# A change to a kernel

A Trainium2 kernel in raw Bass. Each change is traced through the code before it is run; then its result is given, and at the end why.

## The inputs

From the reference program:

~~~python
D_MODEL = 1024
BATCH = 1
SEQ = 512
DEPTH = 2
F32 = jnp.float32
N_MIXERS = 4
N_META = 16
EXPAND = 2
D_INNER = EXPAND * D_MODEL
RMS_EPS = 1e-6
LN_EPS = 1e-5
ROPE_THETA = 10000.0
Q_BLOCK = 128
HY_SHORT = 3
HY_EMB = 33
HY_BANDS = (HY_EMB - 1) // 2
HY_HIDDEN = 64
HY_SHORT_DECAY_PCT = 0.3
HY_LONG_DECAY_PCT = 1.5
HY_DECAY_TARGET = 1e-2
HY_FILTER_EPS = 1e-6
DA_HEAD_DIM = 64
DA_V_DIM = 2 * DA_HEAD_DIM
DA_HEADS = D_INNER // DA_V_DIM
DA_QK = DA_HEADS * 2 * DA_HEAD_DIM
DA_NORM_EPS = 1e-5
GDN_HEAD_DIM = 128
GDN_V_HEADS = D_INNER // GDN_HEAD_DIM
GDN_K_HEADS = GDN_V_HEADS // 2
GDN_QK = GDN_K_HEADS * GDN_HEAD_DIM
GDN_SHORT = 3
GDN_CHUNK = 64
CF_WIDTH = 31
N_A = (DEPTH + 3) // N_MIXERS
N_B = (DEPTH + 2) // N_MIXERS
N_C = (DEPTH + 1) // N_MIXERS
N_D = DEPTH // N_MIXERS
DEPTH_2 = 1
HEAD_DIM = 64
NEG_INF = -1e30
Q_BLOCK_2 = 64
A_HEADS = 8
IDX_HEADS = 8
IDX_DIM = 32
DSA_TOPK_MAX = 256
B_HEADS = 8
B_KV_HEADS = 2
B_GROUP = B_HEADS // B_KV_HEADS
CMP_LEN = 32
def setup_inputs(seed=0):
    out = dict(first_inputs(seed))
    for name, value in second_inputs(seed + 1).items():
        if name != "x":
            out[name + "_2"] = value
    return out
def setup_inputs(seed=0):
    import zlib
    import numpy as np
    out = dict(_drawn_inputs(seed))
    spreads = {}
    factors = {'hy_f_b1': 8.0,
     'hy_f_b2': 6.544,
     'hy_f_b3': 5.294,
     'hy_f_freq': 6.596,
     'da_subln': 3.635,
     'norm_mix_2': 4.785,
     'pe_k_2': 8.0,
     'w1_k_2': 2.672,
     'w2_k_2': 2.895,
     'pe_v_2': 3.696,
     'norm_ffn_2': 2.826,
     'b_group_2': 5.207,
     'b_expert_2': 6.355,
     'norm_final_2': 2.825}
    for name, (base, spread) in spreads.items():
        noise = np.random.default_rng([zlib.crc32(name.encode()), seed]).standard_normal(out[name].shape)
        drawn = base * np.exp(spread * noise) if base else spread * noise
        out[name] = jnp.asarray(drawn.astype(out[name].dtype))
    for name, factor in factors.items():
        out[name] = (out[name] * factor).astype(out[name].dtype)
    return out
~~~

## The kernel

This version passes the check below. Parts that the changes do not touch are left out, as marked.

~~~python
import math
import numpy as np
import concourse.bass as bass
from concourse import mybir
from contextlib import ExitStack
F32 = mybir.dt.float32
F32R = mybir.dt.float32r
I32 = mybir.dt.int32
U32 = mybir.dt.uint32
ALU = mybir.AluOpType
ACT = mybir.ActivationFunctionType
AX = mybir.AxisListType
T = 528
L = 512
NM = 16
D = 1024
# ... lines 17 to 24 left out
LAM_INIT = 0.8 - 0.6 * math.exp(-0.3)
# ... lines 26 to 30 left out
        self.handles, self.counts, self.table = {}, {}, {}
    def mark(self, name, *event):
        return self.step(name, event, 1)
    def land(self, name, *event):
        return self.step(name, event, 16)
    def step(self, name, event, by):
        self.counts[name] = self.counts.get(name, 0) + by
        self.table[name, event] = self.counts[name]
# ... lines 39 to 46 left out
    def wait_ge(self, name, *event):
        self.until(name, self.signals.reached(name, event))
    def own(self, name):
        self.until(name, self.signals.counts.get(name, 0))
# ... lines 51 to 55 left out
    def then_inc(self, handle, by):
        return self
# ... lines 58 to 63 left out
def mm3(e, out, l, r, start, stop):
    e.matmul(out, lhsT=l[0], rhs=r[0], start=start, stop=False)
    e.matmul(out, lhsT=l[0], rhs=r[1], start=False, stop=False)
    return e.matmul(out, lhsT=l[1], rhs=r[0], start=False, stop=stop)
def hi_part(e, hi, src, scale=1.0):
    return e.activation(hi, src, ACT.Copy, bias=0.0, scale=scale)
def lo_part(e, lo, src, hi):
    return e.tensor_tensor(lo, src, hi.bitcast(F32), ALU.subtract)
def act(e, out, in_, func, bias=0.0, scale=1.0, accum=None):
    return e.activation(out, in_, func, bias=bias, scale=scale, accum_out=accum)
def ts(e, out, a, s1, s2, op0, op1=None):
    if op1 is None:
        return e.tensor_scalar(out, a, s1, None, op0)
    return e.tensor_scalar(out, a, s1, s2, op0, op1)
def halves(x):
    return x.rearrange("p (a b) -> p a b", a=2)
# ... lines 80 to 86 left out
def build(nc, stack, I, C, out):
    S = Signals()
    mark, land = S.mark, S.land
    def sb(name, shape, dt, at):
        return nc.alloc_sbuf_tensor_at(name, shape, dt, offset=at, align_bytes=16)
    def wk(w, cols):
        return w.rearrange("(k p) c -> p k c", p=128)[:, :, cols[0]:cols[1]]
    chunks, first = [], {}
    def plan(name, *aps):
        first[name] = len(chunks)
# ... lines 97 to 163 left out
    NR, NS = 3, 2
# ... lines 165 to 174 left out
    def lo_by(i):
        pool = i in even_slots if i >= EX else i % 3 == 0
        return ("w.lo.pool", i) if pool and not gathered(i) else ("w.lo.vec", i)
    def raw_of(i):
        k, c, _ = chunks[i]
        x = raw[i % NR] if i < EX else ex_raw[(i - EX) % ER]
        return x[:, 0:k * c]
    def landing(i):
# ... lines 183 to 191 stand in the diff
    def each_chunk(engine, last):
        while upcoming[engine] <= min(last, len(chunks) - 1):
            upcoming[engine] += 1
            yield upcoming[engine] - 1
    def raw_free(w, i):
        if i >= EX + ER:
            w.wait_ge(*lo_by(i - ER))
        elif i >= EX + NR:
            mix_over(w)
        elif i >= NR:
            w.wait_ge(*lo_by(i - NR))
    def sync_weights(e, w, last):
        for i in each_chunk("sync", last):
            if gathered(i):
                continue
            raw_free(w, i)
            k, c, pieces = chunks[i]
            dst = raw_of(i).rearrange("p (k c) -> p k c", k=k)
            for where, src in pieces:
                e.dma_start(where(dst), src).then_inc(*land(landing(i), i))
# ... lines 212 to 220 left out
    def scalar_weights(e, w, last):
        for i in each_chunk("scalar", last):
            w.wait_ge(landing(i), i)
            if i >= EX + ES:
                w.wait_ge("w.done", i - ES)
            elif i == EX + 3:
# ... lines 227 to 234 stand in the diff
            if lo_by(i)[0] == f"w.lo.{engine}":
                w.wait_ge("w.hi", i)
                hi, lo = split_of(i)
                lo_part(e, lo, raw_of(i), hi).then_inc(*mark(*lo_by(i)))
    at = RING + 8192 * 7
    HN = at
    hn_h, hn_l = (sb(n, [128, 8, T], F32R, HN + 16896 * i) for i, n in enumerate(("hn_h", "hn_l")))
    at += 2 * 16896
    HT = at
    hT = sb("hT", [128, 8, T], F32, at)
    at += 16896
    ident = sb("ident", [128, 128], F32, at)
    ones = sb("ones", [128, 128], F32, at + 512)
    identr = sb("identr", [128, 128], F32R, at + 1024)
    VECN = 400
    vec = sb("vec", [128, VECN], F32, at + 1536)
    at = (at + 1536 + 4 * VECN + 24 + 31) // 32 * 32
    SQ = at
    sq = [sb(f"sq{i}", [128, T], F32, at + 2112 * i) for i in range(2)]
    at += 4224
    FREE = at
    ps = stack.enter_context(nc.psum_tensor("ps", [128, 8, 512], F32))
    bank = [ps[:, i, :] for i in range(8)]
    pairs = [ps[:, 2 * i:2 * i + 2, :] for i in range(4)]
    eps6, eps5 = vec[:, 396:397], vec[:, 397:398]
# ... lines 260 to 266 left out
    col, V, VPLACE = 0, {}, []
# ... lines 268 to 270 left out
        V[name] = vec[:, col:col + n]
# ... lines 272 to 321 left out
            e.tensor_copy(vec[:, 128 * b:128 * b + n], bank[b][:, 0:n]).then_inc(*mark("in.vec", "vec", b))
# ... lines 323 to 330 left out
    def scalar_rstd(e, w, x, src, n, width, eps, r, banks, ready):
        for k in range(width):
            ready(w, k)
            if k >= 2:
                w.wait_ge(f"{x}.pe", "sq", k - 2)
            act(e, sq[k % 2][:, 0:n], src(k), ACT.Square).then_inc(*mark(f"{x}.act", "sq", k))
        w.wait_ge("in.pool", "eps")
        w.wait_ge(f"{x}.pe", "sq", width - 1)
        half = n // 2 if n > 512 else n
        for i in range(n // half):
            act(e, r[:, half * i:half * i + half], banks[i][:, 0:half], ACT.Sqrt, bias=eps,
                scale=1.0 / (128 * width)).then_inc(*mark(f"{x}.act", "sqrt"))
    def tensor_rstd(e, w, x, n, width, banks):
        half = n // 2 if n > 512 else n
        w.wait_ge("in.pool", "ones")
        for k in range(width):
            w.wait_ge(f"{x}.act", "sq", k)
            for i in range(n // half):
                t = e.matmul(banks[i][:, 0:half], lhsT=ones[:], rhs=sq[k % 2][:, half * i:half * i + half],
                             start=(k == 0), stop=(k == width - 1))
            t.then_inc(*mark(f"{x}.pe", "sq", k))
    def vector_rstd(e, w, x, r):
        w.wait_ge(f"{x}.act", "sqrt")
        e.reciprocal(r, r).then_inc(*mark(f"{x}.vec", "r"))
        w.wait_ge(f"{x}.vec", "r")
    def scalar_norm(e, w, x, n, tmp):
        for k in range(8):
            w.wait_ge(f"{x}.vec", "scaled", k)
            hi_part(e, hn_h[:, k, 0:n], tmp[k % 2][:, 0:n]).then_inc(*mark(f"{x}.act", "hi", k))
    def vector_norm(e, w, x, src, g, n, tmp, r):
        for k in range(8):
            if k >= 2:
                w.wait_ge(f"{x}.act", "hi", k - 2)
                normed(w, x, k - 2)
            e.scalar_tensor_tensor(tmp[k % 2][:, 0:n], src(k), g[:, k:k + 1], r[:, 0:n], ALU.mult,
                                   ALU.mult).then_inc(*mark(f"{x}.vec", "scaled", k))
            if k % 2:
                w.wait_ge(f"{x}.act", "hi", k)
                lo_part(e, hn_l[:, k, 0:n], tmp[1][:, 0:n], hn_h[:, k, 0:n]).then_inc(*mark(f"{x}.vec", "lo", k))
    def gpsimd_norm(e, w, x, n, tmp):
        for k in range(0, 8, 2):
            w.wait_ge(f"{x}.act", "hi", k)
            lo_part(e, hn_l[:, k, 0:n], tmp[0][:, 0:n], hn_h[:, k, 0:n]).then_inc(*mark(f"{x}.pool", "lo", k))
    def normed(w, x, k):
        w.wait_ge(f"{x}.vec" if k % 2 else f"{x}.pool", "lo", k)
    def vector_post(e, w, x, y, g, n, r):
        for k in range(8):
            e.scalar_tensor_tensor(y[:, k, :], y[:, k, :], g[:, k:k + 1], r[:, 0:n], ALU.mult,
                                   ALU.mult).then_inc(*mark(f"{x}.vec", "scaled", k))
            if k % 2 == 0:
                w.wait_ge(f"{x}.vec", "scaled", k)
                e.tensor_tensor(hT[:, k, T - n:T], hT[:, k, T - n:T], y[:, k, :], ALU.add).then_inc(*mark(f"{x}.vec", "h", k))
    def gpsimd_post(e, w, x, y, n):
        for k in range(1, 8, 2):
            w.wait_ge(f"{x}.vec", "scaled", k)
            e.tensor_tensor(hT[:, k, T - n:T], hT[:, k, T - n:T], y[:, k, :], ALU.add).then_inc(*mark(f"{x}.pool", "h", k))
    def added(w, x, k):
        w.wait_ge(f"{x}.pool" if k % 2 else f"{x}.vec", "h", k)
    PH = FREE
# ... lines 390 to 446 left out
    def tensor_hyena(e, w):
        w.wait_ge("n0.act", "sqrt")
        for kind, x, step in HY:
            pr = pairs[step % 4]
            pair_free(w, step)
            if kind == "net":
                src = zT if x == 0 else hid0
# ... lines 454 to 462 left out
            wh, wl = parts(n)
# ... lines 464 to 480 left out
    def scalar_hyena(e, w):
        last = first["hyo", 0] - 1
        for kind, x, step in HY:
# ... lines 484 to 491 left out
            src = pr[:, :, 0:264]
# ... lines 493 to 499 left out
            if s < 3:
# ... lines 501 to 506 left out
                act(e, halves(cc[:]), src, ACT.Identity, bias=mb[:, q:q + 1],
                    scale=V["conv_w1"][:, q:q + 1]).then_inc(*mark("hy.act", "evicted", x))
# ... lines 509 to 517 left out
            e.scalar_tensor_tensor(x, y, -c, x, ALU.mult, ALU.add).then_inc(*mark("vec"))
# ... lines 519 to 525 left out
        for kind, x, step in HY:
# ... lines 527 to 543 left out
                e.scalar_tensor_tensor(cc[:], th[h][:], 1.0, cc[:], ALU.add, ALU.mult).then_inc(*mark("hy.vec", "silu", x))
                w.wait_ge("hy.vec", "silu", x)
                e.scalar_tensor_tensor(gg[:, c, :], gg[:, c, :], 0.5, cc[:], ALU.mult, ALU.mult).then_inc(*mark("hy.vec", "done", x))
# ... lines 547 to 560 left out
        for kind, x, step in HY:
# ... lines 562 to 590 left out
    at = RING
# ... lines 592 to 598 left out
    at = HN + 24576
# ... lines 600 to 610 left out
    yh = sb("yh", [128, 16, T], F32R, PH)
    yl = sb("yl", [128, 16, T], F32R, PH + 33792)
# ... lines 613 to 688 left out
            e.tensor_tensor(fsum[0:n, i, z, :], hp[0:n, m, 0:256], hp[0:n, m, 256:512], op).then_inc(*mark("cv.vec", "sum", c, i))
# ... lines 690 to 703 left out
                e.tensor_tensor(fsum[0:n, i, z, :], hp[0:n, m, 0:256], hp[0:n, m, 256:512], op).then_inc(*mark("cv.pool", "sum", c, i))
# ... lines 705 to 802 left out
    def vector_freq(e, w, c, z):
# ... lines 804 to 812 left out
        H, X = hcs[z % 2][0:fn, :], b0[0:fn, :]
# ... lines 814 to 967 left out
    def conv_over(w):
        w.wait_ge("cv.pe", "back", 7, 1)
# ... lines 970 to 972 left out
    def tensor_out(e, w, x, xh, xl, width, ready):
        half = width // 2
        for m in range(8):
            n = first[x, m]
            wh, wl = parts(n)
            pr = pairs[m % 4]
            if m >= 4:
                w.wait_ge(f"{x}.act", "evicted", m - 4)
            w.wait_ge(*lo_by(n))
            for i in range(2):
                for k in range(16):
                    ready(w, k)
                    t = mm3(e, pr[:, i, 0:half], (wh[:, k, :], wl[:, k, :]),
                            (xh[:, k, half * i:half * i + half], xl[:, k, half * i:half * i + half]), k == 0, k == 15)
            t.then_inc(*mark("w.done", n))
    def scalar_out(e, w, x, y, width, m, last):
        n = first[x, m]
        scalar_weights(e, w, min(n + 1, last))
        w.wait_ge("w.done", n)
# ... lines 992 to 1030 stand in the diff
    for i in range(2):
        qk_h.append(sb(f"qk_h{i}", [128, L + T], F32R, at))
        qk_l.append(sb(f"qk_l{i}", [128, L + T], F32R, at + 4160))
        vt_h.append(sb(f"vt_h{i}", [128, 5, 128], F32R, at + 8320))
        vt_l.append(sb(f"vt_l{i}", [128, 5, 128], F32R, at + 10880))
        zb.append(sb(f"zb{i}", [128, L], F32, at + 13440))
        at += 15488
    pT_h = sb("pT_h", [128, 4, L], F32R, at)
    pT_l = sb("pT_l", [128, 4, L], F32R, at + 8192)
    pM_h = sb("pM_h", [16, L], F32R, at + 16384)
# ... lines 1041 to 1066 stand in the diff
                DA.append(("pv", h - 1))
            if h < 15:
                DA.append(("unit", h + 1, i, 0))
            if i:
                DA.append(("turn_p", h, i - 1))
            elif h:
                DA.append(("turn_p", h - 1, 3))
            if i == 2 and h:
                DA.append(("mean_sq", h - 1))
# ... lines 1076 to 1084 stand in the diff
                DA.append(("turn_v", h + 1))
            if i in (1, 2) and h < 15:
                DA.append(("rotated", h + 1, i - 1))
    DA += [("turn_p", 15, 3), ("pv", 15), ("mean_sq", 15)]
    da_turn = {x: n for n, x in enumerate(x for x in DA if x[0] in ("turn_v", "turn_p", "normal"))}
    da_turn_at = list(da_turn)
    def unit_free(w, h, s, i):
        if h or s:
            h, s = (h, s - 1) if s else (h - 1, 3)
            w.wait_ge("da.vec" if s == 3 else "da.act", "unit", h, s, i)
    def turn_free(w, x):
        if da_turn[x]:
            was, *of = da_turn_at[da_turn[x] - 1]
            w.wait_ge("da.vec", {"turn_v": "v", "turn_p": "pT", "normal": "normal"}[was], *of)
    def unit_at(s, i):
        width = L if s in (0, 3) else T
# ... lines 1101 to 1111 stand in the diff
            s, i = of
            sync_weights(e, w, min(first["da", h, s] + 3, first["dao", 0] - 1))
            if s < 2 and i == 1:
                width = unit_at(s, i)[0]
                w.wait_ge("da.act", "unit", h, s, 1)
                if h:
# ... lines 1118 to 1131 stand in the diff
                width, half, a = unit_at(s, i)
                p = pbank[i]
# ... lines 1134 to 1140 stand in the diff
                else:
# ... lines 1142 to 1153 stand in the diff
            elif kind == "scores":
                i, = of
                w.wait_ge("da.vec", "qk", h, 0)
                w.wait_ge("da.vec", "qk", h, 1)
# ... lines 1158 to 1169 left out
            elif kind == "turn_p":
# ... lines 1171 to 1182 left out
                e.transpose(mbank[0:16, c], p[:, 0:16], ident[:]).then_inc(*mark("da.pe", "p16", h, i))
            elif kind == "pv":
# ... lines 1185 to 1187 left out
                w.wait_ge("da.vec", "v16", h)
# ... lines 1189 to 1193 left out
            elif kind == "mean_sq":
                w.wait_ge("da.act", "sq", h)
# ... lines 1196 to 1201 left out
    def tensor_normal(e, w, h, b):
        w.wait_ge("da.vec", "rms", h // 4)
        for j in range(4):
            t = e.matmul(b[:, 128 * j:128 * j + 128], lhsT=ms[:, 4 * h + j:4 * h + j + 1].broadcast_to([128, 128]), rhs=ident[:], start=True, stop=True)
        t.then_inc(*mark("da.pe", "normal", h))
    def vector_normal(e, w, h, b):
# ... lines 1208 to 1232 stand in the diff
                if s < 2:
                    if h:
                        w.wait_ge("da.vec", "qk", h - 1, s)
                    act(e, QR[s][:, sl], src, ACT.Copy, scale=0.125 if s == 0 else 1.0).then_inc(*mark("da.act", "unit", h, s, i))
                elif s == 2:
                    if h:
                        w.wait_ge("da.pe", "v16", h - 1)
# ... lines 1240 to 1248 stand in the diff
                d = slice(0, L) if s == 0 else slice(L, L + T)
                w.wait_ge("da.vec", "turned", h, s)
                if h >= 2:
                    w.wait_ge("da.pe", "scores", h - 2, 3, 1)
# ... lines 1253 to 1266 stand in the diff
                mx, ls = stat[:, z:z + 2], stat[:, z + 2:z + 4]
                p = [p0[i % 2], p1[i % 2]]
                for m in range(2):
                    w.wait_ge("da.vec", "max", h, i, m)
                    act(e, halves(p[m][:]), sc[m][:, :, 0:264], ACT.Exp, bias=mx[:, m:m + 1],
                        accum=ls[:, m:m + 1]).then_inc(*mark("da.act", "exp", h, i, m))
            elif kind == "weigh":
# ... lines 1274 to 1276 left out
                w.wait_ge("da.vec", "lam1", h, i)
                act(e, p[1][:], p[1][:], ACT.Copy, scale=ls[:, 1:2]).then_inc(*mark("da.act", "p1", h, i))
            elif kind == "turn_p":
# ... lines 1280 to 1284 left out
                hi_part(e, pT_h[:, :, c], tbank.rearrange("p (j q) -> p j q", j=4)).then_inc(*mark("da.act", "pT", h, i))
                if i == 3:
                    w.wait_ge("da.pe", "p16", h, 3)
                    hi_part(e, pM_h[:], mbank[0:16, :]).then_inc(*mark("da.act", "pM", h))
            elif kind == "pv":
                w.wait_ge("da.pe", "pv", h)
                act(e, og[:, h, :], mbank, ACT.Copy).then_inc(*mark("da.act", "og", h))
                if h >= 2:
                    w.wait_ge("da.pe", "ms", h - 2)
                act(e, sq[b][:, 0:L], mbank, ACT.Square).then_inc(*mark("da.act", "sq", h))
            elif kind == "mean_sq" and h % 4 == 3:
                c = ms[:, 4 * h - 12:4 * h + 4]
# ... lines 1297 to 1316 stand in the diff
                s, i = of
                n = first["da", h, s]
# ... lines 1319 to 1327 stand in the diff
                d = slice(0, L) if s == 0 else slice(L, L + T)
                w.wait_ge("da.pool", "rope", h, s)
                e.tensor_tensor(QR[s][:, 0:width], QR[s][:, 0:width], QS[s][:, 0:width], ALU.add).then_inc(*mark("da.vec", "turned", h, s))
                w.wait_ge("da.act", "qk", h, s)
# ... lines 1332 to 1341 stand in the diff
                mx, ls = stat[:, z:z + 2], stat[:, z + 2:z + 4]
                p = [p0[i % 2], p1[i % 2]]
                if h or i >= 2:
                    w.wait_ge("da.pe", "p16", *((h, i - 2) if i >= 2 else (h - 1, i + 2)))
                for m in range(2):
                    w.wait_ge("da.pe", "scores", h, i, m)
                    e.tensor_reduce(mx[:, m:m + 1], sc[m][:, :, 0:264], AX.XY, ALU.max, negate=True).then_inc(*mark("da.vec", "max", h, i, m))
            elif kind == "weigh":
# ... lines 1350 to 1353 left out
                e.reciprocal(ls, ls).then_inc(*mark("da.vec", "rsum", h, i))
                w.wait_ge("da.vec", "rsum", h, i)
                e.tensor_tensor(ls[:, 1:2], ls[:, 1:2], stat[:, 2:3], ALU.mult).then_inc(*mark("da.vec", "lam1", h, i))
                w.wait_ge("da.act", "p1", h, i)
                e.scalar_tensor_tensor(p[0][:], p[0][:], ls[:, 0:1], p[1][:], ALU.mult, ALU.add).then_inc(*mark("da.vec", "p", h, i))
            elif kind == "turn_p":
# ... lines 1360 to 1362 left out
                lo_part(e, pT_l[:, :, c], tbank.rearrange("p (j q) -> p j q", j=4), pT_h[:, :, c]).then_inc(*mark("da.vec", "pT", h, i))
                if i == 3:
                    w.wait_ge("da.act", "pM", h)
# ... lines 1366 to 1372 stand in the diff
                e.tensor_copy(ms[:, 4 * h:4 * h + 4], mbank[:, 384:388]).then_inc(*mark("da.vec", "ms", h))
                if h % 4 == 3:
                    c = ms[:, 4 * h - 12:4 * h + 4]
                    w.wait_ge("da.act", "rms", h // 4)
                    e.reciprocal(c, c).then_inc(*mark("da.vec", "rms", h // 4))
# ... lines 1378 to 1385 stand in the diff
                lo_weights(e, w, "pool", min(first["da", h, s] + 1, first["dao", 0] - 1))
# ... lines 1387 to 1393 stand in the diff
    def da_over(w):
        w.wait_ge("da.vec", "og", 15)
        w.wait_ge("da.act", "sq", 15)
        w.wait_ge("da.vec", "ms", 15)
        w.wait_ge("w.done", first["dao", 0] - 1)
        w.wait_ge("da.pe", "ms", 15)
        w.wait_ge("da.pool", "rope", 15, 1)
# ... lines 1401 to 1411 left out
    def og_split(w, h):
        w.wait_ge("dao.pool" if h % 2 else "dao.vec", "lo", h)
# ... lines 1414 to 1459 left out
                e.tensor_copy(pf[:], pi[:]).then_inc(*mark("vec"))
# ... lines 1461 to 1498 left out
    at = A + 24576
# ... lines 1500 to 1509 left out
    at = A + 29184
    R = [sb(f"R{i}", [128, L], F32, at + 2048 * i) for i in range(2)]
    X = [sb(f"X{i}", [128, L], F32, at + 4096 + 2048 * i) for i in range(2)]
# ... lines 1513 to 1518 left out
    at = B
# ... lines 1520 to 1534 left out
    at = B
# ... lines 1536 to 1542 left out
    PT = {"a": ((A + 37376, A + 41472), (A, A + 4096), (B + 22528, B + 26624), (B + 30720, B + 47104)),
          "b": ((A + 37376, A + 41472), (A + 16384, A + 20480), (B, B + 4096), (B + 8192, B + 12288))}
    PT = {z: [[sb(f"pt_{z}{k}{x}", [128, 4, 256], F32R, o) for x, o in zip("hl", at_)] for k, at_ in enumerate(PT[z])] for z in "ab"}
# ... lines 1546 to 1558 left out
    ROT = {0: (ka_h[:], ka_l[:], 0, 1.0, None), 1: (qi_h[:, 0, :], qi_l[:, 0, :], 2, 1.0, None),
# ... lines 1560 to 1573 left out
    def tensor_project(e, w, x):
        name, c, rot, over = PX[x]
        n = first[name]
        wh, wl = parts(n)
# ... lines 1578 to 1590 left out
    def scalar_project(e, w, x):
# ... lines 1592 to 1597 left out
        elif x in (9, 10):
            act(e, craw[x - 9][:, 0:L], b, ACT.Copy).then_inc(*mark("px.act", "left", x))
        elif x in values_at:
            w.wait_ge("cp.vec", "vc")
            act(e, vraw[x][:], b, ACT.Copy).then_inc(*mark("px.act", "left", x))
        else:
            hi, lo, tab, scale, plain = ROT[rot]
# ... lines 1605 to 1645 left out
    def vector_project(e, w, x):
        rot = PX[x][2]
        lo_weights(e, w, "vec", first[PX[x][0]] + 1)
        if rot is not None and ROT[rot][4]:
            hi, lo = ROT[rot][4]
            w.wait_ge("px.act", "plain", rot)
            lo_part(e, lo, R[rot % 2][:], hi).then_inc(*mark("px.vec", "plain", rot))
    def vector_rotated(e, w, rot):
        hi, lo = ROT[rot][0:2]
        r, s = R[rot % 2], X[rot % 2]
        w.wait_ge("px.pool", rot)
        e.tensor_tensor(r[:], r[:], s[:], ALU.add).then_inc(*mark("px.vec", "rotated", rot))
# ... lines 1658 to 1827 left out
    def half(r):
# ... lines 1829 to 1840 left out
    def place_of(n, r):
        z, i, a = PAIRS[n]
        c = slice(128 * (n % 2), 128 * (n % 2) + 128)
        hi, lo = PT["a" if z == "a" else "b"][2 * (n // 2 % 2) + r]
# ... lines 1845 to 1849 left out
    def tensor_gate(e, w, n):
        for x in pieces_of(n):
            z, g, j, p = PIECES[x]
            c = first["gate", z, g]
            wh, wl = parts(c)
# ... lines 1855 to 1979 left out
    def scalar_turn(e, w, n):
        for r in range(2):
            hi, lo, src = place_of(n, r)
# ... lines 1983 to 1994 left out
    def vector_turn(e, w, n):
        for r in range(2):
            hi, lo, src = place_of(n, r)
            w.wait_ge("at.act", "hi", n, r)
            lo_part(e, lo, src, hi).then_inc(*mark("at.vec", "lo", n, r))
    def tensor_compressed_out(e, w, c, a):
# ... lines 2001 to 2007 left out
        hi, lo = cT(i)
# ... lines 2009 to 2012 left out
    def tensor_product(e, w, c):
        z, i, a = PAIRS[2 * c]
        for r in range(2):
# ... lines 2016 to 2019 left out
            hi, lo = PT["a" if z == "a" else "b"][2 * (c % 2) + r]
# ... lines 2021 to 2092 left out
    at = B + 32768
# ... lines 2094 to 2096 left out
    at = A + 38400
# ... lines 2098 to 2165 left out
        wh, wl = parts(n)
# ... lines 2167 to 2259 left out
            e.tensor_reduce(l, cx[:], AX.X, ALU.add).then_inc(*mark("ns.vec", "sum", i))
# ... lines 2261 to 2461 left out
    at = A
# ... lines 2463 to 2474 left out
    before = sb("before", [128, 32, 32], F32, at + 8192)
# ... lines 2476 to 2758 left out
        e.scalar_tensor_tensor(s, s, 1.0, b[:, 0:256], ALU.add, ALU.mult).then_inc(*mark("mo.vec", "silu", n))
# ... lines 2760 to 2781 left out
        wh, wl = parts(c)
# ... lines 2783 to 2886 left out
            e.tensor_tensor(acc[:, j, :], acc[:, j, :], f[:, 0, :], ALU.add).then_inc(*mark("fin.vec", "sum", j))
# ... lines 2888 to 2995 left out
    lo, hi = math.log(1e-2) / 1.5, math.log(1e-2) / 0.3
# ... lines 2997 to 3049 left out
    arrays, I, C = {}, {}, {}
# ... lines 3051 to 3053 left out
        I[name] = nc.dram_tensor("in_" + name, a.shape, mybir.dt.from_np(a.dtype), kind="ExternalInput").ap()
# ... lines 3055 to 3057 left out
        C[name] = nc.dram_tensor("c_" + name, a.shape, mybir.dt.from_np(a.dtype), kind="ExternalInput").ap()
# ... lines 3059 to 3062 left out
~~~

## The check

Each version is built for the chip and then run in the instruction-level simulator with its race detector on. The run must end, and the outputs must be finite and agree with the reference within bounds. A version can fail by a data race, a semaphore race, a deadlock, NaN or inf, wrong values, a read of memory that it has not written, or a refusal by the build. The simulator fills memory that was never written with NaN and refuses most reads of bytes that still belong to an earlier tile. The race detector takes semaphore waits and drains, with what follows from them, as order. Queue order serves between TensorE's matmuls and transposes, except in the row-tile case below; on another engine it does not order a compute instruction's write after an earlier compute instruction's read, whatever the distance. It also counts as data races, when nothing orders them, two engines on one PSUM bank and 32-partition quadrant, reads included; two matmuls from different row tiles of one tiling mode into one bank and quadrant; and two Pool instructions in which different Q7 cores both read or both write the same 16 partitions, the cores being counted from each operand's start partition. A wait on an engine's compute instruction covers its earlier compute instructions. Most reads of SBUF or PSUM bytes last written under another tensor's name are refused, padding included.

## Change 1, to the kernel above

~~~diff
--- before.py
+++ after.py
@@ -183,9 +183,13 @@
         if i < EX:
             return f"w.raw{i % NR}"
         return f"w.gather{(i - EX) % ER}" if gathered(i) else f"w.expert{(i - EX) % ER}"
+    ASIDE = (first["da", 0, 1], first["da", 0, 2])
+    aside = []
     def split_of(i):
         k, c, _ = chunks[i]
         x = (whi[i % NS], wlo[i % NS]) if i < EX else (ex_hi[(i - EX) % ES], ex_lo[(i - EX) % ES])
+        if i in ASIDE:
+            x = aside[ASIDE.index(i)]
         return [y[:, 0:k * c] for y in x]
     def parts(i):
         return [y.rearrange("p (k c) -> p k c", k=chunks[i][0]) for y in split_of(i)]
@@ -227,8 +231,8 @@
                 w.wait_ge("ro.pe", "acc", 3, 1)
             elif i == EX + 2:
                 w.wait_ge("hnd")
-            elif i >= NS:
-                w.wait_ge("w.done", i - NS)
+            elif i >= NS and i not in ASIDE:
+                w.wait_ge("w.done", i - NS if i - NS not in ASIDE else i - 2 * NS)
             hi_part(e, split_of(i)[0], raw_of(i)).then_inc(*mark("w.hi", i))
     def lo_weights(e, w, engine, last):
         for i in each_chunk(engine, last):
@@ -992,39 +996,135 @@
         act(e, halves(y[:, m, :]), pairs[m % 4][:, :, 0:width // 2], ACT.Copy).then_inc(*mark(f"{x}.act", "evicted", m))
     oT = sb("oT", [128, 8, T], F32, HN)
     r1 = sb("r1", [128, T], F32, HN + 16896)
+    HALF = ((0, 272), (272, T))
+    BLOCKS = ((0, 16), (16, 144), (144, 272), (272, 400), (400, T))
+    BLOCKS_OF = ((0, 1, 2), (3, 4))
+    A = FREE
+    r1 = sb("r1", [128, T], F32, A + 84224)
+    lamv = sb("lamv", [128, 4, 64], F32, A + 88448)
+    stat = sb("stat", [128, 64], F32, A + 89472)
+    rt1, rt2 = stat[:, 24:29], stat[:, 32:37]
+    aside += [[sb(f"aside{i}{x}", [128, 1024], F32R, A + 67584 + 8192 * i + 4096 * j) for j, x in enumerate("hl")] for i in range(2)]
+    def tensor_sums(e, w, at, k, blocks, begin, end):
+        for j in blocks:
+            a = BLOCKS[j][0]
+            t = e.matmul(bank[6][:, at + j:at + j + 1], lhsT=sq[k % 2][:, a:a + 128], rhs=ones[:, 0:1],
+                         start=(begin and j == blocks[0]), stop=(end and j == blocks[-1]))
+        return t
+    def tensor_spread(e, w, r, z):
+        for j in BLOCKS_OF[z]:
+            a, b = BLOCKS[j]
+            t = e.matmul(bank[7 - z][:, a - HALF[z][0]:b - HALF[z][0]], lhsT=r[:, j:j + 1].broadcast_to([128, 128]),
+                         rhs=ident[:, 0:b - a], start=True, stop=True)
+        return t
+    def out_pair(m):
+        return pairs[m % 3][:, :, 0:264]
     def sync_hyo(e, w):
         conv_over(w)
         w.wait_ge("cv.vec", "fl", 7, 2)
         e.dma_start(hT[:].rearrange("p k t -> p (k t)"), hkeep).then_inc(*land("keep", "back"))
-        sync_weights(e, w, first["hyo", 7] + 3)
+        e.dma_start(lamv[:].rearrange("p a b -> p (a b)"),
+                    I["da_lambda"].rearrange("a b c -> a (b c)")[0, :].partition_broadcast(128)).then_inc(*land("lamv"))
+        sync_weights(e, w, first["da", 0, 1])
+        w.wait_ge(*lo_by(first["hyo", 5]))
+        w.wait_ge(*lo_by(first["hyo", 7]))
+        e.dma_start(cs_t[:], C["rope"][0]).then_inc(*land("rope"))
+        e.dma_start(sn_t[:], C["rope"][1]).then_inc(*land("rope"))
+        sync_weights(e, w, first["da", 0, 2])
     def tensor_hyo(e, w):
         conv_over(w)
-        tensor_out(e, w, "hyo", yh, yl, T, lambda w, k: w.wait_ge("cv.pool", "y", k // 2, k % 2))
-        w.wait_ge("hyo.act", "evicted", 7)
-        tensor_rstd(e, w, "p0", T, 8, bank[6:8])
+        w.wait_ge("in.pool", "ones")
+        for m in range(8):
+            n = first["hyo", m]
+            wh, wl = parts(n)
+            if m >= 3:
+                w.wait_ge("hyo.vec", "evicted", m - 3)
+            w.wait_ge(*lo_by(n))
+            for i in range(2):
+                c = slice(264 * i, 264 * i + 264)
+                for k in range(16):
+                    w.wait_ge("cv.pool", "y", k // 2, k % 2)
+                    t = mm3(e, out_pair(m)[:, i], (wh[:, k, :], wl[:, k, :]), (yh[:, k, c], yl[:, k, c]), k == 0, k == 15)
+            t.then_inc(*mark("w.done", n))
+            if m:
+                w.wait_ge("hyo.act", "sq", m - 1)
+                tensor_sums(e, w, 304, m - 1, range(5), m == 1, False).then_inc(*mark("hyo.pe", "sum", m - 1))
+        w.wait_ge("hyo.act", "sq", 7)
+        tensor_sums(e, w, 304, 7, range(5), False, True).then_inc(*mark("hyo.pe", "sum", 7))
+        w.wait_ge("hyo.vec", "r")
+        for z in range(2):
+            tensor_spread(e, w, rt1, z).then_inc(*mark("hyo.pe", "r", z))
     def scalar_hyo(e, w):
         conv_over(w)
         for m in range(8):
-            scalar_out(e, w, "hyo", oT, T, m, len(chunks))
-        scalar_rstd(e, w, "p0", lambda k: oT[:, k, :], T, 8, eps6, r1, bank[6:8], lambda w, k: w.own("hyo.act"))
+            n = first["hyo", m]
+            scalar_weights(e, w, n + 1 if m < 7 else first["da", 0, 2])
+            if m == 2:
+                w.wait_ge("hyo.vec", "lam0")
+                act(e, stat[:, 0:2], stat[:, 0:2], ACT.Exp).then_inc(*mark("hyo.act", "lam"))
+            if m == 6:
+                w.wait_ge("in.pool", "eps")
+                act(e, stat[:, 40:41], eps6, ACT.Sqrt).then_inc(*mark("hyo.act", "table"))
+            w.wait_ge("w.done", n)
+            if m >= 2:
+                w.wait_ge("hyo.pe", "sum", m - 2)
+            act(e, halves(sq[m % 2][:, 0:T]), out_pair(m), ACT.Square).then_inc(*mark("hyo.act", "sq", m))
+        w.wait_ge("hyo.pe", "sum", 7)
+        act(e, rt1, bank[6][:, 304:309], ACT.Sqrt, bias=eps6, scale=1.0 / D).then_inc(*mark("hyo.act", "sqrt"))
+        w.wait_ge("hyo.pe", "r", 1)
+        act(e, r1[:, 272:T], bank[6][:, 0:256], ACT.Copy).then_inc(*mark("hyo.act", "r"))
     def vector_hyo(e, w):
         conv_over(w)
         for m in range(8):
-            lo_weights(e, w, "vec", first["hyo", m] + 1)
-        vector_rstd(e, w, "p0", r1[:])
-        w.wait_ge("keep", "back")
-        vector_post(e, w, "p0", oT, V["post0"], T, r1)
+            lo_weights(e, w, "vec", first["hyo", m] + 1 if m < 7 else first["da", 0, 2])
+            if m == 2:
+                w.wait_ge("lamv")
+                e.tensor_tensor(lamv[:, 0, :], lamv[:, 0, :], lamv[:, 1, :], ALU.mult).then_inc(*mark("hyo.vec", "lamv"))
+                e.tensor_tensor(lamv[:, 2, :], lamv[:, 2, :], lamv[:, 3, :], ALU.mult).then_inc(*mark("hyo.vec", "lamv"))
+                w.wait_ge("hyo.vec", "lamv")
+                e.tensor_reduce(stat[:, 0:2], lamv[:, 0:4:2, :], AX.X, ALU.add).then_inc(*mark("hyo.vec", "lam0"))
+            if m == 3:
+                w.wait_ge("hyo.act", "lam")
+                e.tensor_tensor(stat[:, 2:3], stat[:, 1:2], stat[:, 0:1], ALU.subtract).then_inc(*mark("hyo.vec", "lam"))
+                w.wait_ge("hyo.vec", "lam")
+                ts(e, stat[:, 2:3], stat[:, 2:3], -LAM_INIT, None, ALU.add).then_inc(*mark("hyo.vec", "lam1"))
+                ts(e, stat[:, 3:4], V["subln"], 0.5 * (1.0 - LAM_INIT), None, ALU.mult).then_inc(*mark("hyo.vec", "lam1"))
+            w.wait_ge("hyo.act", "sq", m)
+            ts(e, halves(oT[:, m, :]), out_pair(m), V["post0"][:, m:m + 1], None, ALU.mult).then_inc(*mark("hyo.vec", "evicted", m))
+        w.wait_ge("hyo.act", "sqrt")
+        e.reciprocal(rt1, rt1).then_inc(*mark("hyo.vec", "r"))
     def gpsimd_hyo(e, w):
         conv_over(w)
         for m in range(8):
-            lo_weights(e, w, "pool", first["hyo", m] + 1)
-        w.wait_ge("keep", "back")
-        gpsimd_post(e, w, "p0", oT, T)
-    def hyo_over(w):
-        w.wait_ge("w.done", first["hyo", 7])
-        w.wait_ge("p0.vec", "h", 6)
-        w.wait_ge("p0.pool", "h", 7)
-    A = FREE
+            lo_weights(e, w, "pool", first["hyo", m] + 1 if m < 7 else first["da", 0, 2])
+    def vector_step(e, w, z):
+        c = slice(*HALF[z])
+        r = r1[:, c] if z else bank[7][:, 0:272]
+        def low(k):
+            w.wait_ge("n1.act", "hi", z, k)
+            e.scalar_tensor_tensor(hn_l[:, k, c], hT[:, k, c], V["pre1"][:, k:k + 1], hn_h[:, k, c].bitcast(F32), ALU.mult,
+                                   ALU.subtract).then_inc(*mark("n1.vec", "lo", z, k))
+        w.wait_ge("hyo.pe", "r", z)
+        if z:
+            w.wait_ge("hyo.act", "r")
+        for k in range(8):
+            w.wait_ge("hyo.vec", "evicted", k)
+            e.tensor_tensor(oT[:, k, c], oT[:, k, c], r, ALU.mult).then_inc(*mark("n1.vec", "scaled", z, k))
+            w.wait_ge("n1.vec", "scaled", z, k)
+            w.wait_ge("keep", "back")
+            e.tensor_tensor(hT[:, k, c], hT[:, k, c], oT[:, k, c], ALU.add).then_inc(*mark("n1.vec", "h", z, k))
+            if k:
+                low(k - 1)
+        low(7)
+    def scalar_step(e, w, z, k):
+        c = slice(*HALF[z])
+        w.wait_ge("n1.vec", "h", z, k)
+        hi_part(e, hn_h[:, k, c], hT[:, k, c], V["pre1"][:, k:k + 1]).then_inc(*mark("n1.act", "hi", z, k))
+        if k >= 2:
+            w.wait_ge("n1.pe", "sum", z, k - 2)
+        else:
+            w.wait_ge("hyo.pe", "sum", 6 + k)
+        act(e, sq[k % 2][:, c], hT[:, k, c], ACT.Square).then_inc(*mark("n1.act", "sq", z, k))
     og = sb("og", [128, 16, L], F32, A)
     at = A + 32768
     qk_h, qk_l, vt_h, vt_l, zb = [], [], [], [], []
@@ -1041,26 +1141,21 @@
     pM_l = sb("pM_l", [16, L], F32R, at + 18432)
     at += 20480
     p0 = [sb(f"p0{i}", [128, T], F32, at + 2112 * i) for i in range(2)]
-    lamv = sb("lamv", [128, 4, 64], F32, at + 4224)
-    stat = sb("stat", [128, 64], F32, at + 4224 + 1024)
     ms = sb("ms", [128, 64], F32, at + 5504 + 4224)
     qr1, qs1 = (sb(n, [128, T], F32, at + 5504 + 2112 * i) for i, n in enumerate(("qr1", "qs1")))
     at += 5504 + 4224 + 256
+    rrb = sb("rrb", [128, T], F32, at)
+    tz = sb("tz", [128, 256], F32, at + 2112)
+    at += 2112 + 1024
     assert at <= TOP
     spare = [RING + 8192 * i + 4096 for i in range(7)]
     cs_t, sn_t, qr0, qs0, p1a, p1b, ov = (sb(f"sp{i}", [128, T], F32, s) for i, s in enumerate(spare))
     p1 = [p1a, p1b]
-    rr = sb("rr", [128, T], F32, A)
-    dtmp = [sb(f"dtmp{i}", [128, T], F32, A + 2112 * (i + 1)) for i in range(2)]
     sc = [ps[:, 2 + 2 * m:4 + 2 * m, :] for m in range(2)]
     tbank, mbank, pbank = bank[6], bank[7], [bank[0], bank[1]]
     QR, QS = (qr0, qr1), (qs0, qs1)
-    DA = []
-    for s in range(4):
-        DA += [("unit", 0, s, 0), ("unit", 0, s, 1)]
-        if s in (1, 2):
-            DA.append(("rotated", 0, s - 1))
-    DA += [("v16", 0), ("turn_v", 0)]
+    DA = [("unit", 0, s, i) for s in range(4) for i in range(2)]
+    DA += [("v16", 0), ("turn_v", 0), ("silu", 0, 0), ("rotated", 0, 0), ("silu", 0, 1), ("rotated", 0, 1)]
     for h in range(16):
         for i in range(4):
             if i == 1 and h:
@@ -1076,9 +1171,13 @@
             if i == 3 and h < 15:
                 DA.append(("v16", h + 1))
             DA.append(("scores", h, i))
+            if i == 3 and h < 15:
+                DA.append(("silu", h + 1, 0))
             if h < 15:
                 DA.append(("unit", h + 1, i, 1))
             DA.append(("weigh", h, i))
+            if i == 3 and h < 15:
+                DA.append(("silu", h + 1, 1))
             if i == 2 and h > 4:
                 DA.append(("normal", h - 5))
             if i == 3 and h < 15:
@@ -1101,11 +1200,6 @@
         half = width // 2
         return width, half, T - width + half * i
     def sync_da(e, w):
-        hyo_over(w)
-        e.dma_start(cs_t[:], C["rope"][0]).then_inc(*land("rope"))
-        e.dma_start(sn_t[:], C["rope"][1]).then_inc(*land("rope"))
-        e.dma_start(lamv[:].rearrange("p a b -> p (a b)"),
-                    I["da_lambda"].rearrange("a b c -> a (b c)")[0, :].partition_broadcast(128)).then_inc(*land("rope"))
         for kind, h, *of in DA:
             if kind != "unit":
                 continue
@@ -1118,14 +1212,37 @@
                     w.wait_ge("da.vec", "turned", h - 1, s)
                 for j in range(4):
                     e.dma_start(QS[s][32 * j:32 * j + 32, 0:width], QR[s][32 * (j ^ 1):32 * (j ^ 1) + 32, 0:width]).then_inc(*land(f"swap{s}", h))
+    def first_bank(s, i):
+        return bank[(2, 4, 0)[s] + i]
+    def tensor_first(e, w, s, i, k):
+        n = first["da", 0, s]
+        wh, wl = parts(n)
+        width, half, a = unit_at(s, i)
+        w.wait_ge(*lo_by(n))
+        w.wait_ge("n1.vec", "lo", i, k)
+        t = mm3(e, first_bank(s, i)[:, 0:half], (wh[:, k, :], wl[:, k, :]), (hn_h[:, k, a:a + half], hn_l[:, k, a:a + half]), k == 0, k == 7)
+        if k == 7:
+            t.then_inc(*(mark("w.done", n) if i else mark("da.pe", "unit", 0, s)))
+    def tensor_first_head(e, w):
+        w.wait_ge("hyo.vec", "evicted", 7)
+        w.wait_ge("hyo.act", "r")
+        for z in range(2):
+            for k in range(8):
+                w.wait_ge("n1.act", "sq", z, k)
+                tensor_sums(e, w, 304, k, BLOCKS_OF[z], k == 0 and z == 0, k == 7 and z == 1).then_inc(*mark("n1.pe", "sum", z, k))
+                for s in range(2 if z else 3):
+                    tensor_first(e, w, s, z, k)
+        for k in range(8):
+            tensor_first(e, w, 2, 1, k)
+        w.wait_ge("n1.vec", "r")
+        for z in range(2):
+            tensor_spread(e, w, rt2, z).then_inc(*mark("n1.pe", "r", z))
     def tensor_da(e, w):
-        hyo_over(w)
-        tensor_rstd(e, w, "n1", T, 8, bank[6:8])
-        w.wait_ge("n1.act", "sqrt")
+        tensor_first_head(e, w)
         for x in DA:
             kind, h, *of = x
             b = h % 2
-            if kind == "unit":
+            if kind == "unit" and (h or of[0] == 3):
                 s, i = of
                 n = first["da", h, s]
                 wh, wl = parts(n)
@@ -1134,7 +1251,7 @@
                 w.wait_ge(*lo_by(n))
                 unit_free(w, h, s, i)
                 for k in range(8):
-                    normed(w, "n1", k)
+                    w.wait_ge("n1.vec", "lo", 1, k)
                     t = mm3(e, p[:, 0:half], (wh[:, k, :], wl[:, k, :]), (hn_h[:, k, a:a + half], hn_l[:, k, a:a + half]), k == 0, k == 7)
                 if i:
                     t.then_inc(*mark("w.done", n))
@@ -1142,12 +1259,15 @@
                     t.then_inc(*mark("da.pe", "unit", h, s))
             elif kind == "v16":
                 w.wait_ge("da.act", "unit", h, 2, 1)
+                w.wait_ge("n1.act", "r", 0)
                 if h >= 2:
                     w.wait_ge("da.vec", "ms", h - 2)
                 e.transpose(mbank[0:16, 384:512], ov[:, 0:16], ident[:]).then_inc(*mark("da.pe", "v16", h))
             elif kind == "turn_v":
                 w.wait_ge("da.act", "unit", h, 2, 1)
                 turn_free(w, x)
+                w.wait_ge("n1.act", "r", 0)
+                w.wait_ge("n1.act", "r", 1)
                 for j in range(4):
                     t = e.transpose(tbank[:, 128 * j:128 * j + 128], ov[:, 16 + 128 * j:144 + 128 * j], ident[:])
                 t.then_inc(*mark("da.pe", "v", h))
@@ -1208,25 +1328,45 @@
         w.wait_ge("da.pe", "normal", h)
         w.wait_ge("da.vec", "og", h)
         e.tensor_tensor(og[:, h, :], og[:, h, :], b, ALU.mult).then_inc(*mark("da.vec", "normal", h))
+    def scalar_first(e, w, s, i):
+        width, half, a = unit_at(s, i)
+        sl = slice(half * i, half * i + half)
+        if i:
+            w.wait_ge("w.done", first["da", 0, s])
+        else:
+            w.wait_ge("da.pe", "unit", 0, s)
+        act(e, (QR[0], QR[1], ov)[s][:, sl], first_bank(s, i)[:, 0:half], ACT.Copy,
+            scale=0.125 if s == 0 else 1.0).then_inc(*mark("da.act", "unit", 0, s, i))
+    def scalar_first_head(e, w):
+        for z in range(2):
+            for k in range(8):
+                scalar_step(e, w, z, k)
+                if z and 2 <= k < 5:
+                    scalar_first(e, w, k - 2, 0)
+            if z == 0:
+                scalar_weights(e, w, first["da", 0, 3])
+        w.wait_ge("n1.pe", "sum", 1, 7)
+        act(e, rt2, bank[6][:, 304:309], ACT.Sqrt, bias=eps6, scale=1.0 / D).then_inc(*mark("n1.act", "sqrt"))
+        for s in range(3):
+            scalar_first(e, w, s, 1)
+        for z in range(2):
+            a, b = HALF[z]
+            w.wait_ge("n1.pe", "r", z)
+            act(e, rrb[:, a:b], bank[7 - z][:, 0:b - a], ACT.Copy).then_inc(*mark("n1.act", "r", z))
     def scalar_da(e, w):
-        hyo_over(w)
-        w.wait_ge("da.vec", "lam0")
-        act(e, stat[:, 0:2], stat[:, 0:2], ACT.Exp).then_inc(*mark("da.act", "lam"))
-        scalar_rstd(e, w, "n1", lambda k: hT[:, k, :], T, 8, eps6, rr, bank[6:8], lambda w, k: added(w, "p0", k))
-        scalar_norm(e, w, "n1", T, dtmp)
-        w.own("n1.act")
-        w.wait_ge("n1.vec", "lo", 7)
-        w.wait_ge("n1.pool", "lo", 6)
+        scalar_first_head(e, w)
         for kind, h, *of in DA:
             b = h % 2
-            if kind == "unit":
+            if kind == "unit" and (h or of[0] == 3):
                 s, i = of
                 n = first["da", h, s]
                 width, half, a = unit_at(s, i)
                 sl = slice(half * i, half * i + half)
                 src = pbank[i][:, 0:half]
                 scalar_weights(e, w, min(n + 1, first["dao", 0] - 1))
-                if i:
+                if s == 3:
+                    w.wait_ge("da.vec", "unit", h, s, i)
+                elif i:
                     w.wait_ge("w.done", n)
                 else:
                     w.wait_ge("da.pe", "unit", h, s)
@@ -1240,9 +1380,9 @@
                         w.wait_ge("da.pe", "v", h - 1)
                     act(e, ov[:, sl], src, ACT.Copy).then_inc(*mark("da.act", "unit", h, s, i))
                 else:
-                    if h >= 2:
-                        w.wait_ge("da.vec", "og", h - 2)
-                    act(e, zb[b][:, sl], src, ACT.Tanh, scale=0.5).then_inc(*mark("da.act", "unit", h, s, i))
+                    if h or i:
+                        w.wait_ge("da.vec", "silu", *((h, 0) if i else (h - 1, 1)))
+                    act(e, tz[:], zb[b][:, sl], ACT.Tanh, scale=0.5).then_inc(*mark("da.act", "unit", h, s, i))
             elif kind == "rotated":
                 s, = of
                 width = L if s == 0 else T
@@ -1253,14 +1393,17 @@
                 hi_part(e, qk_h[b][:, d], QR[s][:, 0:width]).then_inc(*mark("da.act", "qk", h, s))
             elif kind == "turn_v":
                 w.wait_ge("da.pe", "v", h)
+                w.wait_ge("n1.vec", "r")
                 if h >= 2:
                     w.wait_ge("da.pe", "pv", h - 2)
-                hi_part(e, vt_h[b][:, 0:4, :], tbank.rearrange("p (j d) -> p j d", j=4)).then_inc(*mark("da.act", "v", h))
+                for j in range(4):
+                    hi_part(e, vt_h[b][:, j, :], tbank[:, 128 * j:128 * j + 128], rt2[:, j + 1:j + 2]).then_inc(*mark("da.act", "v", h))
             elif kind == "v16":
                 w.wait_ge("da.pe", "v16", h)
+                w.wait_ge("n1.vec", "r")
                 if h >= 2:
                     w.wait_ge("da.pe", "pv", h - 2)
-                hi_part(e, vt_h[b][0:16, 4, :], mbank[0:16, 384:512]).then_inc(*mark("da.act", "v16", h))
+                hi_part(e, vt_h[b][0:16, 4, :], mbank[0:16, 384:512], rt2[0:16, 0:1]).then_inc(*mark("da.act", "v16", h))
             elif kind == "scores":
                 i, = of
                 z = 8 + 8 * (i % 2)
@@ -1297,20 +1440,16 @@
                 w.wait_ge("da.vec", "ms", h)
                 act(e, c, c, ACT.Sqrt, bias=eps5, scale=1.0 / 128).then_inc(*mark("da.act", "rms", h // 4))
     def vector_da(e, w):
-        hyo_over(w)
+        for z in range(2):
+            vector_step(e, w, z)
+        w.wait_ge("n1.act", "sqrt")
+        e.reciprocal(rt2, rt2).then_inc(*mark("n1.vec", "r"))
+        lo_weights(e, w, "vec", first["da", 0, 3])
         w.wait_ge("rope")
-        e.tensor_tensor(lamv[:, 0, :], lamv[:, 0, :], lamv[:, 1, :], ALU.mult).then_inc(*mark("da.vec", "lamv"))
-        e.tensor_tensor(lamv[:, 2, :], lamv[:, 2, :], lamv[:, 3, :], ALU.mult).then_inc(*mark("da.vec", "lamv"))
-        w.own("da.vec")
-        e.tensor_reduce(stat[:, 0:2], lamv[:, 0:4:2, :], AX.X, ALU.add).then_inc(*mark("da.vec", "lam0"))
-        w.wait_ge("da.act", "lam")
-        e.tensor_tensor(stat[:, 2:3], stat[:, 1:2], stat[:, 0:1], ALU.subtract).then_inc(*mark("da.vec", "lam"))
-        w.own("da.vec")
-        ts(e, stat[:, 2:3], stat[:, 2:3], -LAM_INIT, None, ALU.add).then_inc(*mark("da.vec", "lam"))
-        ts(e, stat[:, 3:4], V["subln"], 0.5 * (1.0 - LAM_INIT), None, ALU.mult).then_inc(*mark("da.vec", "lam"))
-        vector_rstd(e, w, "n1", rr[:])
-        vector_norm(e, w, "n1", lambda k: hT[:, k, :], V["pre1"], T, dtmp, rr)
-        w.own("da.vec")
+        w.wait_ge("n1.act", "r", 0)
+        w.wait_ge("n1.act", "r", 1)
+        for t in (cs_t, sn_t):
+            e.tensor_tensor(t[:], t[:], rrb[:], ALU.mult).then_inc(*mark("n1.vec", "rope"))
         for kind, h, *of in DA:
             b = h % 2
             if kind == "unit":
@@ -1319,9 +1458,16 @@
                 lo_weights(e, w, "vec", min(n + 1, first["dao", 0] - 1))
                 if s == 3:
                     sl = slice(256 * i, 256 * i + 256)
-                    w.wait_ge("da.act", "unit", h, s, i)
-                    e.scalar_tensor_tensor(zb[b][:, sl], zb[b][:, sl], 1.0, pbank[i][:, 0:256], ALU.add,
-                                           ALU.mult).then_inc(*mark("da.vec", "unit", h, s, i))
+                    if i:
+                        w.wait_ge("w.done", n)
+                    else:
+                        w.wait_ge("da.pe", "unit", h, s)
+                    e.tensor_tensor(zb[b][:, sl], pbank[i][:, 0:256], rrb[:, 16 + 256 * i:272 + 256 * i], ALU.mult).then_inc(*mark("da.vec", "unit", h, s, i))
+            elif kind == "silu":
+                i, = of
+                sl = slice(256 * i, 256 * i + 256)
+                w.wait_ge("da.act", "unit", h, 3, i)
+                e.scalar_tensor_tensor(zb[b][:, sl], tz[:], 1.0, zb[b][:, sl], ALU.add, ALU.mult).then_inc(*mark("da.vec", "silu", h, i))
             elif kind == "rotated":
                 s, = of
                 width = L if s == 0 else T
@@ -1332,10 +1478,13 @@
                 lo_part(e, qk_l[b][:, d], QR[s][:, 0:width], qk_h[b][:, d]).then_inc(*mark("da.vec", "qk", h, s))
             elif kind == "turn_v":
                 w.wait_ge("da.act", "v", h)
-                lo_part(e, vt_l[b][:, 0:4, :], tbank.rearrange("p (j d) -> p j d", j=4), vt_h[b][:, 0:4, :]).then_inc(*mark("da.vec", "v", h))
+                for j in range(4):
+                    e.scalar_tensor_tensor(vt_l[b][:, j, :], tbank[:, 128 * j:128 * j + 128], rt2[:, j + 1:j + 2], vt_h[b][:, j, :].bitcast(F32), ALU.mult,
+                                           ALU.subtract).then_inc(*mark("da.vec", "v", h))
             elif kind == "v16":
                 w.wait_ge("da.act", "v16", h)
-                lo_part(e, vt_l[b][0:16, 4, :], mbank[0:16, 384:512], vt_h[b][0:16, 4, :]).then_inc(*mark("da.vec", "v16", h))
+                e.scalar_tensor_tensor(vt_l[b][0:16, 4, :], mbank[0:16, 384:512], rt2[0:16, 0:1], vt_h[b][0:16, 4, :].bitcast(F32), ALU.mult,
+                                       ALU.subtract).then_inc(*mark("da.vec", "v16", h))
             elif kind == "scores":
                 i, = of
                 z = 8 + 8 * (i % 2)
@@ -1366,7 +1515,7 @@
                     lo_part(e, pM_l[:], mbank[0:16, :], pM_h[:]).then_inc(*mark("da.vec", "pM", h))
             elif kind == "pv":
                 w.wait_ge("da.act", "og", h)
-                w.wait_ge("da.vec", "unit", h, 3, 1)
+                w.wait_ge("da.vec", "silu", h, 1)
                 e.scalar_tensor_tensor(og[:, h, :], og[:, h, :], stat[:, 3:4], zb[b][:], ALU.mult, ALU.mult).then_inc(*mark("da.vec", "og", h))
             elif kind == "mean_sq":
                 w.wait_ge("da.pe", "ms", h)
@@ -1378,8 +1527,6 @@
             elif kind == "normal":
                 vector_normal(e, w, h, tbank)
     def gpsimd_da(e, w):
-        hyo_over(w)
-        gpsimd_norm(e, w, "n1", T, dtmp)
         for kind, h, *of in DA:
             if kind == "unit":
                 s, i = of
@@ -1387,7 +1534,7 @@
                 if s < 2 and i == 1:
                     width = unit_at(s, i)[0]
                     c = slice(T - width, T)
-                    w.wait_ge("rope")
+                    w.wait_ge("n1.vec", "rope")
                     w.wait_ge(f"swap{s}", h)
                     e.tensor_tensor(QR[s][:, 0:width], QR[s][:, 0:width], cs_t[:, c], ALU.mult).then_inc(*mark("da.pool", "rope", h, s))
                     e.tensor_tensor(QS[s][:, 0:width], QS[s][:, 0:width], sn_t[:, c], ALU.mult).then_inc(*mark("da.pool", "rope", h, s))
~~~

### Trace

**Step 1. Hunks in order.**
- `ASIDE`: chunks da(0,1) and da(0,2) get private hi/lo split buffers. The `w.done` wait skips them, and a chunk whose slot predecessor is aside waits on `i - 2 * NS`.
- hyo stage: `r1`, `lamv`, `stat` and `aside` move to A+67584 and above. Output pairs become `pairs[m % 3]`, sums go to bank 6 columns 304:309, spreads to banks 7 and 6. The rope tables are loaded here.
- `vector_step`/`scalar_step`: post-norm, residual add and the hi/lo split of hT·g, in two token halves.
- da buffers: `rrb` and `tz` are new; `rr` and `dtmp` go. The `DA` prologue is reordered and gains `silu` entries.
- sync/tensor/scalar heads: `tensor_first` in banks 0–5, rt2 in `stat[:, 32:37]`, `hyo_over` removed.
- unit s=3: the vector engine writes `zb`, the scalar engine writes `tz`, a later `silu` combines them. `v16`/`turn_v` take rt2 as scale.
- gpsimd: the norm is removed and rope waits on `n1.vec`.

**Step 2. Aside slots.** Let n be first["hyo",0], with consecutive planning of hyo and da chunks (the plan lines are left out). da(0,0)=n+8 waits `w.done` of n+6. n+9 and n+10 wait on no slot. n+11 has i-2=n+9 in `ASIDE`, so it waits on n+7, the last user of that slot. n+12 has i-2=n+10 aside and waits on n+8. Each matches the real last reader of the slot.

**Step 3. Space.** p0 starts at A+84224; `rrb` lies at A+94208 to 96320, `tz` at 96320 to 97344. The aside buffers end at 67584+16384=83968. From RING, FREE is 57344+33792+16896+1536+1600+24, rounded up, +4224 = 115424, so the end is RING+212768. 208 KiB is 212992. RING and TOP are left out, so the total cannot be compared exactly. `assert at <= TOP` guards it.

**Step 4. Names.** `sb("r1", ...)` now appears twice, at HN+16896 and at A+84224. Does a repeated name stop the build? The Trainium skill does not say, and no verdict rests on it. Reads and writes use only the second `r1`.

**Step 5. hyo banks.** For m=0,1,2 the pairs are banks 0-1, 2-3, 4-5; m=3 waits "evicted",0 and m=7 waits "evicted",4. The scalar engine squares `out_pair(m)`, and the vector engine reads it only after `w.wait_ge("hyo.act", "sq", m)`, so they do not meet on a bank. Bank 6 sums: only the first matmul of k=0 has start, and columns 305–308 then overwrite because their bits are clear. The Trainium skill's PSUM page states that start clears bits over the whole bank and quadrants, not data, so this idiom holds. Spread z=1 into bank 6 follows "hyo.vec r", which follows the sqrt read. The n1 sums wait "hyo.act r".

**Step 6. oT against hn_h.** Both start at HN with the same layout. `scalar_step` writes `hn_h[:, k, c]` after "n1.vec h",z,k, which is the last read of `oT[:, k, c]`. The new `r1` no longer lies under hn_l. Spread arithmetic: lhsT is column j broadcast, rhs is identity, so column t of the output is r of token a+t on every partition; widths 16+128+128=272 and 128+128=256 agree with `HALF`.

**Step 7. Heads.** The tensor engine's z=0 sums for k wait "n1.act sq". The scalar engine's k≥2 square waits "n1.pe sum" k-2, and k=0,1 wait hyo sums 6,7. At z=1, k=2 `scalar_first(0,0)` needs da(0,0)'s half 0, whose matmuls ended in z=0. The sqrt needs sum(1,7), which needs sq(1,7), already issued. After rt2 the vector reciprocal releases the spreads, and the `rrb` copies release the rope scaling. No circle here.

**Step 8. The reordered prologue.** The list now begins unit(0,s,i) for s=0..3, i=0,1, then `("v16", 0), ("turn_v", 0), ("silu", 0, 0), ("rotated", 0, 0), ("silu", 0, 1), ...`. Each engine walks `DA` in this order. Is the single `tz` buffer freed in time?

Scalar, unit(0,3,0): h=0 and i=0, so no silu wait. It waits "da.vec unit" 0,3,0 and writes `tz`.

Scalar, unit(0,3,1): `if h or i:` is true, so `w.wait_ge("da.vec", "silu", *((h, 0) if i else (h - 1, 1)))` becomes a wait on silu(0,0). Only afterwards can the scalar engine reach v16(0), where it marks "da.act v16" 0.

Vector: unit(0,3,0) needs the tensor engine only and completes; unit(0,3,1) waits `w.done` and completes. Next is v16(0): `w.wait_ge("da.act", "v16", h)` with h=0. silu(0,0) stands behind v16(0) and turn_v(0) in the vector stream.

So scalar unit(0,3,1) waits on vector silu(0,0), behind vector v16(0), which waits on scalar v16(0), behind scalar unit(0,3,1). That is a closed circle.

**Step 9. Can the circle open?** The "da.vec" threshold for silu(0,0) counts the marks before it, v16 and turn_v among them, so earlier marks cannot reach it. Only the vector engine's loop marks silu. The scalar branch cannot skip its wait: s=3 falls to the `else`, and the filter `(h or of[0] == 3)` admits unit(0,3,1). The engines' instruction streams are in order at a wait.

**Step 10. The same buffer for later heads.** In head h, i=3, the list reads unit(h+1,3,0), turn_p(h,2), v16(h+1), scores, silu(h+1,0), unit(h+1,3,1), weigh, silu(h+1,1). There silu(.,0) precedes unit(.,3,1), so the scalar wait is satisfied; for (h+1,3,0) it asks silu(h,1), long past. The circle belongs to head 0 alone.

**Step 11. Other places, briefly.** `tensor_tensor` for `zb` and `scalar_tensor_tensor` for `vt_l` each take one PSUM tensor input, which is legal. The cs_t/sn_t loads wait on the lo parts of hyo 5 and 7; which raw slots lie there rests on left-out lines. pT_h and p0 overlay aside and `r1` only after exp, far behind their readers.

**Step 12. Weighing.** The circle of step 8 arises on every schedule, before any scores are computed. The repeated name and the tight space are unproven. The forecast is that the kernel stops with the scalar and vector engines waiting on each other in the attention prologue: a deadlock.

Verdict before the run: it deadlocks (chance of passing: 4 in 100).

### Result

The version deadlocked.

~~~text
DeadlockException: Deadlock detected!
simulate(): machine quiescent with 30 timeline(s) still parked — deadlock:
  core 0 I-10629: parked on SemWait { wait: SyncWait { sync_type: semaphore, id: 145, ant_name: Some("s_w_hi"), wait_mode: sem_ge_imm, wait_value: Some(46), wait_reg: None }, receive_overhead_ns: 35 }
  core 0 I-18617: parked on SemWait { wait: SyncWait { sync_type: semaphore, id: 172, ant_name: Some("s_da_vec"), wait_mode: sem_ge_imm, wait_value: Some(10), wait_reg: None }, receive_overhead_ns: 12 }
  core 0 I-2248: parked on SemWait { wait: SyncWait { sync_type: semaphore, id: 172, ant_name: Some("s_da_vec"), wait_mode: sem_ge_imm, wait_value: Some(8), wait_reg: None }, receive_overhead_ns: 8 }
[cut]
~~~

## Trying a fix

Step 8 found this circle. The `s_da_vec` wait for 8 of `I-2248` is `silu(0,0)`: marks 1 and 2 units, 3 `v16`, 4 to 7 `turn_v`. The repair puts `silu(0,0)` between the two s=3 units, as step 10 shows for later heads.

~~~diff
--- before.py
+++ after.py
@@ -1156,5 +1156,6 @@
     QR, QS = (qr0, qr1), (qs0, qs1)
     DA = [("unit", 0, s, i) for s in range(4) for i in range(2)]
-    DA += [("v16", 0), ("turn_v", 0), ("silu", 0, 0), ("rotated", 0, 0), ("silu", 0, 1), ("rotated", 0, 1)]
+    DA.insert(-1, ("silu", 0, 0))
+    DA += [("v16", 0), ("turn_v", 0), ("rotated", 0, 0), ("silu", 0, 1), ("rotated", 0, 1)]
     for h in range(16):
         for i in range(4):
~~~

The vector engine now reaches `silu(0,0)` after `unit(0,3,0)`, needing only the scalar engine's first write of `tz`, so its mark falls to 2 and the scalar wait in `unit(0,3,1)` can end. No buffer is added, and the single `tz` stays guarded. The remaining risk is a race or wrong value in the attention heads that the deadlock hid; the printed waits there look complete, so a pass is likely. Chance of passing: 86 in 100.

The patched version passed the check.

The pass confirms that `silu(0,0)` ahead of `unit(0,3,1)` ends the circle, and no race or wrong value appeared behind it; the patched version was not run on a chip. The patch cures the fault and keeps the single `tz` and its waits. It gives up one freedom: the vector engine's second `zb` product of head 0 now stands behind the first tanh. Step 10's list shows no other place to mend.

## Why change 1 failed

A wait on another engine can end only if nothing ahead of the awaited mark, in that engine's order, needs what the waiting engine does after its wait. The rule comes from the in-order streams that all walk `DA`. Before the change the tanh went straight into `zb[b]`, one buffer per head parity and each half in its own slice, so the second tanh of head 0 waited for no vector mark.

A chip would hang too (not run): the skill pages give ScalarE and VectorE strict FIFO queues and name unsatisfiable semaphore waits as a cause of hangs.

The trace in hindsight. The forecast was right, by the right cause. Step 8 decided it, and step 9 closed the escape. One side claim in step 8 is false: "unit(0,3,0) needs the tensor engine only". That vector branch first calls `lo_weights`, which waits "w.hi" from the scalar engine; scalar supplies it in `scalar_weights` before its own wait, so the circle stands. Two smaller slips change nothing: in step 1 only `r1` moves, since `lamv` and `stat` keep their addresses A+88448 and A+89472 and `aside` is new; in step 11 `p0` is written by the exp itself, not after it. The result settles two doubts: the second `sb("r1", ...)` and the space total of step 3 did not stop the build, and the patched version keeps both. Step 2 rested on left-out plan lines, step 3 on unseen RING and TOP, and step 11 left the raw slots under cs_t and sn_t open; the patched version passes without altering those lines.

To carry over. When several engines walk one shared work list and a single buffer gains a free-wait, check the prologue separately from the loop: nothing that the freeing engine meets before its mark may need, directly or through another engine, what the refilling engine does after its wait. Placing the freeing entry ahead of the refilling one is a simple way, not the only one: here `silu(0,0)` right after `unit(0,3,1)` and before `v16(0)` would also open this circle (not run).
